# A change to a kernel

A Trainium2 kernel in raw Bass. Each change is traced through the code before it is run; then its result is given, and at the end why.

## The inputs

From the reference program:

~~~python
D_MODEL = 1024
BATCH = 1
SEQ = 256
DEPTH = 1
N_META = 16
POOL_WIDTH = D_MODEL // 2
POOL_WINDOWS = (2, 4, 8, 16)
POOL_GROUP = POOL_WIDTH // len(POOL_WINDOWS)
N_HEADS = 8
HEAD_DIM = 64
ATTN_WIDTH = N_HEADS * HEAD_DIM
Q_BLOCK = 128
RMS_EPS = 1e-6
IN_SIZES = (POOL_WIDTH, POOL_WIDTH, ATTN_WIDTH, ATTN_WIDTH, ATTN_WIDTH, ATTN_WIDTH, N_HEADS, D_MODEL, D_MODEL)
N_IN = 2 * POOL_WIDTH + 4 * ATTN_WIDTH + N_HEADS + 2 * D_MODEL
DEPTH_2 = 2
CHUNK = 64
EPS = 1e-6
N_A_LAYERS = DEPTH_2 // 2
N_B_LAYERS = DEPTH_2 - N_A_LAYERS
A_HEADS = 6
A_HEAD_DIM = 128
A_WIDTH = A_HEADS * A_HEAD_DIM
CONV_K = 4
B_HEADS = 6
QK_NOPE = 128
QK_ROPE = 64
V_HEAD = 128
Q_LORA = 256
KV_LORA = 256
B_WIDTH = B_HEADS * V_HEAD
ROPE_THETA = 10000.0
N_MEM = 256
MEM_HEADS = 4
MEM_HEAD_DIM = 64
MEM_WIDTH = MEM_HEADS * MEM_HEAD_DIM
D_FF = 2816
MIX_WIDTH = A_WIDTH + MEM_WIDTH
A_IN = 4 * A_WIDTH + 2 * A_HEADS + MEM_WIDTH
B_IN = Q_LORA + MEM_WIDTH
_drawn_inputs = setup_inputs
def setup_inputs(seed=0):
    out = dict(first_inputs(seed))
    for name, value in second_inputs(seed + 1).items():
        if name != "x":
            out[name + "_2"] = value
    return out
def setup_inputs(seed=0):
    import zlib
    import numpy as np
    out = dict(_drawn_inputs(seed))
    spreads = {}
    factors = {'norm_g': 4.756,
     'ffn1_norm_2': 4.481,
     'mix_norm_2': 3.507,
     'ffn2_norm_2': 5.605,
     'mem_norm_2': 8.0,
     'a_out_norm_2': 5.469,
     'b_q_norm_2': 8.0,
     'kv_in_norm_2': 8.0,
     'kv_lat_norm_2': 8.0,
     'final_norm_2': 2.814}
    for name, (base, spread) in spreads.items():
        noise = np.random.default_rng([zlib.crc32(name.encode()), seed]).standard_normal(out[name].shape)
        drawn = base * np.exp(spread * noise) if base else spread * noise
        out[name] = __import__('jax').numpy.asarray(drawn.astype(out[name].dtype))
    for name, factor in factors.items():
        out[name] = (out[name] * factor).astype(out[name].dtype)
    return out
~~~

## The kernel

This version passes the check below. Parts that the changes do not touch are left out, as marked.

~~~python
from contextlib import ExitStack
import numpy as np
import concourse.bass as bass
from concourse import mybir
F32 = mybir.dt.float32
F32R = mybir.dt.float32r
I32 = mybir.dt.int32
ALU = mybir.AluOpType
ACT = mybir.ActivationFunctionType
AX = mybir.AxisListType
P = 128
D = 1024
KC = D // P
SEQ = 256
META = 16
TOK = META + SEQ
FF = 2816
FT = FF // P
# ... lines 19 to 23 left out
TWO_PI = 2.0 * np.pi
_PART = round((TWO_PI - 6.28125) * 2 ** 20) / 2 ** 20
TWO_PI_PARTS = (6.28125, _PART, TWO_PI - 6.28125 - _PART)
ROUNDER = 1.5 * 2 ** 23
PI_DOWN = 3.141592502593994
STREAM = [
    ("w_in1", 20, 8), ("w_pool", 1, 2), ("w_up", 4, 8), ("w_out1", 4, 8), ("w_memkv", 4, 8),
# ... lines 31 to 38 stand in the diff
    FIRST_SLAB[_name] = _s
    _s += _n
SLABS = _s
BLOCKS = [b for _, n, b in STREAM for _ in range(n)]
WHERE = [(name, i) for name, n, _ in STREAM for i in range(n)]
RAW = 4
RING = 4
UNIT = 11 * P
def first_unit(name):
    return 2 * FIRST_SLAB[name]
TILES = [
    ("forget", 1), ("in1", 39), ("pool", 4), ("up", 8), ("out1", 8), ("memkv", 8),
# ... lines 51 to 57 stand in the diff
for _name, _n in TILES:
    FIRST_TILE[_name] = _t
    _t += _n
BA_TILE = FIRST_TILE["in_a"] + 3
def in_tile(t):
    return FIRST_TILE["in_a"] + (t if t < 3 else t + 1)
NORMS = [("in1", 8), ("mem", 8), ("end1", 8), ("ffn_a1", 8), ("mix_a", 8), ("ffn_a2", 8),
         ("kv", 8), ("kvlat", 2), ("mix_b", 8), ("ffn_b2", 8), ("end2", 8)]
NORM = {name: n for n, (name, _) in enumerate(NORMS)}
SQ0 = {name: sum(c for _, c in NORMS[:n]) for n, (name, _) in enumerate(NORMS)}
SPLITS = ["in1", "mem", "ffn_a1", "mix_a", "ffn_a2", "ffn_b1", "mix_b", "ffn_b2"]
XG0 = {name: 8 * n for n, name in enumerate(SPLITS)}
GAINS = ["in1", "end1", "mem", "ffn_a1", "mix_a", "ffn_a2", "kv", "ffn_b1", "mix_b", "ffn_b2", "end2"]
GAIN = {name: 8 * n for n, name in enumerate(GAINS)}
# ... lines 72 to 86 left out
K_MASK2 = K_MASK1 + N_MASK1
N_MASK2 = 128 + 256
K_LEV = K_MASK2 + N_MASK2
# ... lines 90 to 97 stand in the diff
FFN_NORM = {"a1": "ffn_a1", "a2": "ffn_a2", "b1": "ffn_b1", "b2": "ffn_b2"}
FFN_THEN = {"a1": "mix_a", "a2": "kv", "b1": "mix_b", "b2": "end2"}
SCALE = {"forget": HD1 ** -0.5, "mem_a": 64 ** -0.5, "mem_b": 64 ** -0.5, "mla": (128 + 64) ** -0.5}
def kind(a):
    return "forget" if a < MEM_A else "mem_a" if a < MEM_B else "mem_b" if a < MLA else "mla"
def copies_before(a):
    return a if a < MEM_A else a + 1
def outputs_before(a):
    return (min(a, MLA) - MEM_A) // 2 + max(a - MLA, 0)
def program(nc, dram, out):
    with ExitStack() as ctx:
        def place(name, at, shape, dtype=F32):
            return (nc.alloc_sbuf_tensor_at(name, list(shape), dtype, offset=at),
                    (at + int(np.prod(shape[1:])) * 4 + 31) // 32 * 32)
        x, at = place("x", (nc.sbuf_base + 31) // 32 * 32, [P, KC, SEQ])
        xg_hi, at = place("xg_hi", at, [P, KC, TOK], F32R)
# ... lines 114 to 116 left out
        w_hi, at = place("w_hi", at, [P, RING, UNIT], F32R)
        w_lo, at = place("w_lo", at, [P, RING, UNIT], F32R)
# ... lines 119 to 127 left out
        cos, at = place("cos", at, [P, SEQ])
        sin, at = place("sin", at, [P, SEQ])
# ... lines 130 to 234 left out
        lat_hi, at = place("lat_hi", at, [P, 2, SEQ], F32R)
        lat_lo, at = place("lat_lo", at, [P, 2, SEQ], F32R)
        rot_s, at_s = place("rot_s", at, [P, 3, SEQ])
# ... lines 238 to 242 left out
        q_nope, at = place("q_nope", at, [P, 6, SEQ])
        q_rope, at = place("q_rope", at, [P, 3, SEQ])
# ... lines 245 to 250 left out
        q_var_c, q_scale, q_neg = small[:, 40:42], small[:, 42:44], small[:, 44:46]
# ... lines 252 to 258 left out
        main = [ctx.enter_context(nc.psum_tensor(f"main{i}", [P, 512], F32)) for i in range(4)]
        side = [ctx.enter_context(nc.psum_tensor(f"side{i}", [P, 512], F32)) for i in range(4)]
        def sem(name):
            return ctx.enter_context(nc.semaphore(name))
        landed = [sem(f"landed{r}") for r in range(RAW)]
        hi_ready, lo_ready = sem("hi_ready"), sem("lo_ready")
        unit_used = sem("unit_used")
        evac = sem("evac")
        par_in, x_in, mem_in, pos_in, wf_in, wba_in, const_in, mask_in = (
            sem(n) for n in ("par_in", "x_in", "mem_in", "pos_in", "wf_in", "wba_in", "const_in", "mask_in"))
# ... lines 269 to 276 stand in the diff
        consts_set, ident_ready = sem("consts_set"), sem("ident_ready")
        small_hi, small_lo, extra_done = sem("small_hi"), sem("small_lo"), sem("extra_done")
        col_ready, col_copied = sem("col_ready"), sem("col_copied")
        f_ready, f_act, c_ready = sem("f_ready"), sem("f_act"), sem("c_ready")
        scores_ready, rowmax_ready, exp_ready = sem("scores_ready"), sem("rowmax_ready"), sem("exp_ready")
# ... lines 282 to 311 left out
        rope_ready = sem("rope_ready")
# ... lines 313 to 316 left out
        def gain(name, m):
            return par[:, GAIN[name] + m:GAIN[name] + m + 1] if isinstance(m, int) else \
                par[:, bass.ds(m + GAIN[name], 1)]
        def piece(tensor, u, b, n=1):
            return tensor[:, u % RING, b * P:(b + n) * P]
# ... lines 322 to 376 left out
        def _(act):
            local = [0]
            def link(ins):
                local[0] += 1
                ins.then_inc(act_chain, 1)
                act.wait_ge(act_chain, local[0])
            def split_hi(u, off=0):
                s = u // 2
                n = BLOCKS[s] * P
                if u % 2 == 0:
                    act.wait_ge(landed[s % RAW], 16 * (s // RAW + 1) + off * 2)
                if u >= RING:
                    act.wait_ge(unit_used, u - RING + 1 + off)
                act.activation(w_hi[:, u % RING, 0:n], raw[:, s % RAW, u % 2, 0:n],
                               ACT.Copy).then_inc(hi_ready, 1)
            def slot(u, off=0):
                if u + RING < 2 * SLABS:
                    split_hi(u + RING, off)
            def square_free(c, off=0):
                if c >= 2:
                    act.wait_ge(acc_done, c - 1 + off)
            def square(src, n, c):
                act.activation(sq[:, c % 2, 0:n], src, ACT.Square).then_inc(sq_ready, 1)
            def scale_hi(dst, src, g):
                act.activation(dst, src, ACT.Copy, scale=g).then_inc(xh_ready, 1)
# ... lines 402 to 407 left out
            def exps(a):
# ... lines 409 to 413 left out
                for t, (c, n) in enumerate(parts):
                    i = 2 * (a % 2) + t
                    act.activation(buf[:, c:c + n], src[:, c:c + n], ACT.Exp, bias=neg_max[:, i:i + 1],
                                   scale=q_scale[:, t:t + 1] if kind(a) == "mla" else SCALE[kind(a)], accum_out=row_sum[:, i:i + 1]).then_inc(exp_ready, 1)
            def copy_pt(a):
                act.wait_ge(pt_ready, a + 1 if kind(a) == "forget" else a + 2)
                if a > 0:
                    act.wait_ge(heads_done, a)
                n = 512 if kind(a).startswith("mem") else 384
                act.activation(probs_t(a)[:, 0:n], side[1][:, 0:n], ACT.Copy).then_inc(pt_copied, 1)
# ... lines 424 to 443 left out
            for u in range(40):
# ... lines 445 to 457 left out
                if u == 7:
                    act.wait_ge(ang_ready, 1)
                    act.activation(cos[:, :], ang[:, :], ACT.Sin).then_inc(trig, 1)
                    act.wait_ge(ang_ready, 2)
                    act.activation(sin[:, :], turn[:, :], ACT.Sin).then_inc(trig, 1)
# ... lines 463 to 507 left out
            for m in range(KC):
                act.wait_ge(sum_done, m + 1)
                act.activation(xg_hi[:, m, 0:SEQ], merged[:, m % 2, :], ACT.Copy).then_inc(merged_hi, 1)
# ... lines 511 to 525 left out
            def residual(m, t, c, name, i, per):
                act.wait_ge(evac, t + m + 1 + i * per)
                row = m if isinstance(i, int) else i * per + m
# ... lines 529 to 535 left out
            def ffn(which):
# ... lines 537 to 541 left out
                def up(t, i=0):
# ... lines 543 to 546 left out
                    row = t if isinstance(i, int) else i * 4 + t
                    act.wait_ge(hid_ready, f * FT + t + 1 + i * 4)
                    act.activation(h_hi[:, row, :], hid[:, t % 2, :], ACT.Copy).then_inc(h_hi_ready, 1)
# ... lines 550 to 555 left out
                last = which == "b2"
# ... lines 557 to 640 left out
            for s in range(23):
# ... lines 642 to 648 left out
                if 3 <= s < 21:
# ... lines 650 to 653 left out
                    act.activation(inv_x[:, n % 2, :], main[n % 2][:, :], ACT.Copy).then_inc(x_copied, 1)
# ... lines 655 to 659 left out
            def new_values(dst, j, seen):
                act.wait_ge(rec_pe, seen)
                act.activation(dst[:, 3 * j:3 * j + 3, :], main[j][:, 0:3 * P], ACT.Copy).then_inc(rec_act, 1)
# ... lines 663 to 686 left out
            act.wait_ge(o_copied, outputs_before(MEM_B))
# ... lines 688 to 703 left out
            for t, tile in enumerate((FIRST_TILE["gu_b0"], FIRST_TILE["gu_b0_up"])):
# ... lines 705 to 710 left out
                act.wait_ge(hid_ready, f * FT + t + 1)
# ... lines 712 to 719 left out
            u0 = first_unit("w_in_b")
            for j in range(2):
                slot(u0 + j)
                act.wait_ge(evac, FIRST_TILE["in_b"] + j + 1)
                act.activation(lat_hi[:, j, :], lat[:, j, :], ACT.Copy, scale=par[:, C_QLAT + j:C_QLAT + j + 1])\
                   .then_inc(lat_hi_ready, 1)
                act.activation(qsq[:, j, :], lat[:, j, :], ACT.Square).then_inc(qsq_ready, 1)
            slot(u0 + 2)
            slot(u0 + 3)
# ... lines 729 to 750 stand in the diff
            for h in range(4):
                split_hi(out0 + 4 + h)
# ... lines 753 to 771 stand in the diff
        def _(dve):
            local = [0]
            def link(ins):
                local[0] += 1
                ins.then_inc(dve_chain, 1)
                dve.wait_ge(dve_chain, local[0])
            def low(dst, src, hi):
                return dve.tensor_tensor(dst, src, hi.bitcast(F32), ALU.subtract)
            def split_lo(u, off=0):
                s = u // 2
                n = BLOCKS[s] * P
                dve.wait_ge(hi_ready, u + 1 + off)
                low(w_lo[:, u % RING, 0:n], raw[:, s % RAW, u % 2, 0:n],
                    w_hi[:, u % RING, 0:n]).then_inc(lo_ready, 1)
            def slot(u, off=0):
                if u + RING - 1 < 2 * SLABS:
                    split_lo(u + RING - 1, off)
            def unit_done(u, off=0):
                dve.wait_ge(unit_used, u + 1 + off)
# ... lines 791 to 795 left out
            def add(n, c, off=0):
# ... lines 797 to 799 left out
                dve.tensor_tensor(acc[:, 0:n], acc[:, 0:n], sq[:, c % 2, 0:n], ALU.add).then_inc(acc_done, 1)
# ... lines 801 to 839 left out
            def normalise(a):
                buf, *parts = score_parts(a)
                i = 2 * (a % 2)
                dve.wait_ge(exp_ready, 2 * a + 2)
                link(dve.reciprocal(row_inv[:, i:i + 2], row_sum[:, i:i + 2]))
                for t, (c, n) in enumerate(parts):
                    dve.tensor_scalar(buf[:, c:c + n], buf[:, c:c + n], row_inv[:, i + t:i + t + 1], None, ALU.mult)\
                       .then_inc(probs_ready, 1)
# ... lines 848 to 866 left out
            dve.wait_ge(extra_done, 1)
            dve.tensor_tensor(lf[:, :], main[0][0:8, 0:TOK], rstd[0:8, 0:TOK], ALU.mult).then_inc(evac, 1)
            dve.wait_ge(evac, 1)
            dve.tensor_scalar(lf[:, :], lf[:, :], par[0:8, C_BF:C_BF + 1], None, ALU.add).then_inc(f_ready, 1)
            split_lo(2)
            def taken(dst, t, scale, rows=P, c=0):
                n = 1
                for s in dst.shape[1:]:
                    n *= s
                return dve.tensor_tensor(dst, main[t % 4][0:rows, c:c + n], scale, ALU.mult)
            for u in range(40):
# ... lines 878 to 917 left out
                elif not 8 <= u < 12:
# ... lines 919 to 928 left out
                    taken(dst, t, scale).then_inc(evac, 1)
# ... lines 930 to 961 left out
            for m in range(KC):
# ... lines 963 to 968 left out
                dve.tensor_tensor(merged[:, m % 2, :], gated[:, m % 2, 0:SEQ], gated[:, m % 2, SEQ:2 * SEQ],
                                  ALU.add).then_inc(sum_done, 1)
# ... lines 971 to 973 left out
                low(xg_lo[:, m, 0:SEQ], merged[:, m % 2, :], xg_hi[:, m, 0:SEQ]).then_inc(merged_split, 1)
# ... lines 975 to 979 left out
            for m in range(KC):
                scale_lo(mem_lo[:, m, :], mem_x[:, m, :], gain("mem", m), mem_hi[:, m, :], XG0["mem"] + m)
                unit_done(first_unit("w_out1") + m)
                dve.tensor_tensor(x[:, m, :], main[(t0 + m) % 4][:, 0:SEQ], x[:, m, :], ALU.add).then_inc(evac, 1)
# ... lines 984 to 995 left out
            for j in range(KC):
# ... lines 997 to 1003 left out
                if part < 2:
                    unit_done(first_unit("w_memkv") + j)
                    taken(mem_k[:, layer, part, :], t0 + j, rstd_mem[:, :]).then_inc(evac, 1)
# ... lines 1007 to 1014 left out
            def residual(m, t, name, alpha, i, per, between=None):
                row = m if isinstance(i, int) else i * per + m
                off = 0 if isinstance(i, int) else i * per
                xm = x[:, row, :]
                dve.scalar_tensor_tensor(xm, main[(t + m) % 4][:, 0:SEQ], alpha, xm, ALU.mult, ALU.add).then_inc(evac, 1)
# ... lines 1020 to 1031 left out
            def ffn(which):
# ... lines 1033 to 1037 left out
                def hidden(t, i=0):
# ... lines 1039 to 1041 left out
                    taken(gate_n[:, t % 2, :], t0 + 2 * t, rstd[:, 0:SEQ]).then_inc(evac, 1)
                    slot(u0 + 2 * t, i * 8)
                    unit_done(u0 + 2 * t + 1, i * 8)
                    taken(hid[:, t % 2, :], t0 + 2 * t + 1, rstd[:, 0:SEQ]).then_inc(evac, 1)
# ... lines 1046 to 1107 left out
            for t in range(26):
                if t == 3:
                    dve.wait_ge(extra_done, 2)
                    taken(ba[:, :], BA_TILE, rstd[0:38, 0:SEQ], 38).then_inc(evac, 1)
# ... lines 1112 to 1115 left out
                if t < 18:
                    if t >= 2:
                        dve.wait_ge(conv_done, t - 1)
                    taken(cx[:, t % 2, 3:3 + SEQ], in_tile(t), rstd[:, 0:SEQ]).then_inc(evac, 1)
# ... lines 1120 to 1206 left out
            dve.scalar_tensor_tensor(o_sum, side[3][:, 0:12].rearrange("p (c h) -> p c h", c=2), 1.0 / DK, q_eps,
                                     ALU.mult, ALU.add).then_inc(og_dve, 1)
# ... lines 1209 to 1233 left out
            for j in range(2):
                unit_done(u0 + j)
                taken(c_kv[:, j, :], t0 + j, rstd[:, 0:SEQ]).then_inc(evac, 1)
# ... lines 1237 to 1242 left out
            taken(rot_k[:, 0, :], t0, rstd[:, 0:SEQ]).then_inc(evac, 1)
            u0, f = first_unit("w_gu_b0"), FFNS.index("b1")
            for t, tile in enumerate((FIRST_TILE["gu_b0"], FIRST_TILE["gu_b0_up"])):
                unit_done(u0 + 2 * t)
                taken(gate_n[:, t, :], tile, rstd[:, 0:SEQ]).then_inc(evac, 1)
# ... lines 1248 to 1254 left out
                taken(hid[:, t, :], tile + 1, rstd[:, 0:SEQ]).then_inc(evac, 1)
                dve.wait_ge(silu_ready, f * FT + t + 1)
# ... lines 1257 to 1259 left out
                dve.wait_ge(hid_ready, f * FT + t + 1)
                dve.wait_ge(h_hi_ready, f * FT + t + 1)
                low(h_lo[:, t, :], hid[:, t, :], h_hi[:, t, :]).then_inc(h_ready, 1)
                if t == 0:
# ... lines 1264 to 1266 left out
                    dve.wait_ge(extra_done, 3)
                    dve.tensor_tensor(rot_k[:, 0, :], rot_k[:, 0, :], cos[:, :], ALU.mult)
                    taken(rot_k[:, 1, :], FIRST_TILE["krot"], sin[:, :]).then_inc(evac, 1)
# ... lines 1270 to 1272 left out
                    ins.then_inc(rope_ready, 1)
            t0, u0 = FIRST_TILE["knope"], first_unit("w_knope")
            for j in range(2):
                unit_done(u0 + j)
                for h in range(3 * j, 3 * j + 3):
                    dve.tensor_copy(k_nope[:, h, :], main[(t0 + h) % 4][:, 0:SEQ]).then_inc(evac, 1)
# ... lines 1279 to 1282 left out
            for i in range(4):
                c, n = (0, 512) if i % 2 == 0 else (512, 256)
                dve.tensor_copy(v_mla[:, i // 2, c:c + n], main[(t0 + i) % 4][:, 0:n]).then_inc(evac, 1)
# ... lines 1286 to 1288 left out
            t0, u0 = FIRST_TILE["in_b"], first_unit("w_in_b")
            for j in range(2):
                unit_done(u0 + j)
                taken(lat[:, j, :], t0 + j, rstd[:, 0:SEQ]).then_inc(evac, 1)
                slot(u0 + j)
                dve.wait_ge(lat_hi_ready, 2 + j)
                dve.scalar_tensor_tensor(lat_lo[:, j, :], lat[:, j, :], par[:, C_QLAT + j:C_QLAT + j + 1],
                                         lat_hi[:, j, :].bitcast(F32), ALU.mult, ALU.subtract).then_inc(lat_ready, 1)
            for j in range(2):
                unit_done(u0 + 2 + j)
                for i, half in enumerate((slice(0, 64), slice(64, P))):
                    ins = dve.tensor_tensor(qm_b[half, 2 * j + i, :], main[(t0 + 2 + j) % 4][half, 0:SEQ],
                                            rstd[half, 0:SEQ], ALU.mult)
                ins.then_inc(evac, 1)
                slot(u0 + 2 + j)
            dve.wait_ge(q_summed, 1)
# ... lines 1305 to 1373 stand in the diff
                dve.scalar_tensor_tensor(x[:, m, :], x[:, m, :], gain("end2", m), rstd[:, 0:SEQ], ALU.mult, ALU.mult)\
                   .then_inc(out_ready, 1)
        @block.gpsimd
        def _(gp):
            done = 0
            def link(ins):
                nonlocal done
                done += 1
                ins.then_inc(pool_chain, 1)
                gp.wait_ge(pool_chain, done)
# ... lines 1384 to 1388 left out
            link(gp.tensor_copy(turns4[:, 0, :], pos[:, :]))
            link(gp.tensor_scalar(angle, turns4[:, 0, :], par[:, C_INV:C_INV + 1], None, ALU.mult))
            for dst, quarter in ((ang, 0.25), (turn, 0.0)):
                link(gp.tensor_scalar(turns, angle, 1.0 / TWO_PI, quarter, ALU.mult, ALU.add))
                link(gp.tensor_scalar(turns, turns, ROUNDER, None, ALU.add))
                link(gp.tensor_scalar(turns, turns, -ROUNDER, None, ALU.add))
# ... lines 1395 to 1461 left out
            for s in range(21):
# ... lines 1463 to 1470 left out
                gp.tensor_tensor(inv_c[:, s % 2, :].rearrange("p (n i) -> p n i", n=4), n_lo[:, 4 * g:4 * g + 4, :],
                                 mask.unsqueeze(1).to_broadcast([P, 4, P]), ALU.mult).then_inc(c_masked, 1)
# ... lines 1473 to 1475 left out
            gp.memset(k_rope[64:P, 0, :], 0.0).then_inc(cleared, 1)
            gp.memset(k_rope[0:64, 1, :], 0.0).then_inc(cleared, 1)
            gp.wait_ge(evac, FIRST_TILE["in_b"] + 1)
            gp.memset(qm_b[64:P, :, :].rearrange("p (g i) n -> p g i n", i=2)[:, :, 0, :], 0.0).then_inc(cleared, 1)
            gp.memset(qm_b[0:64, :, :].rearrange("p (g i) n -> p g i n", i=2)[:, :, 1, :], 0.0).then_inc(cleared, 1)
# ... lines 1481 to 1486 stand in the diff
                    gp.wait_ge(acc_clear, NORM["ffn_b2"] + 1)
                gp.wait_ge(sq_ready, c + 1)
                gp.wait_ge(acc_done, c)
                gp.tensor_tensor(acc[:, 0:SEQ], acc[:, 0:SEQ], sq[:, c % 2, 0:SEQ], ALU.add).then_inc(acc_done, 1)
        @block.tensor
        def _(pe):
            def bank_of(t, off=0):
                if t >= 4:
                    pe.wait_ge(evac, t - 3 + off)
                return main[t % 4]
            def triple(dst, a_hi, a_lo, b_hi, b_lo, first, last):
                pe.matmul(dst, a_hi, b_hi, start=first, stop=False)
                pe.matmul(dst, a_lo, b_hi, start=False, stop=False)
                return pe.matmul(dst, a_hi, b_lo, start=False, stop=last)
            def unit_begin(u, off=0):
                pe.wait_ge(lo_ready, u + 1 + off)
            def unit_end(ins):
                ins.then_inc(unit_used, 1)
            def project(u, dst, hi, lo, off=0, first=None, ready=xg_ready):
                unit_begin(u, off)
# ... lines 1507 to 1510 left out
                unit_end(ins)
            xs_hi, xs_lo = xg_hi[:, :, 0:SEQ], xg_lo[:, :, 0:SEQ]
            def norm_sum(name, n=SEQ):
                pe.wait_ge(acc_done, SQ0[name] + dict(NORMS)[name])
# ... lines 1515 to 1517 left out
            def scores(a):
                last = a - 2 if a >= MEM_A else a - 1
                if a == MEM_A:
                    pe.wait_ge(turn_copied, 18)
                if a == MEM_B:
                    pe.wait_ge(cleared, 4)
                if a == MEM_B + 1:
                    pe.wait_ge(root_ready, NORM["mix_b"] + 1)
                if last >= 0 and kind(last).startswith("mem"):
                    pe.wait_ge(exp_ready, 2 * last + 2)
                elif last >= 0:
                    pe.wait_ge(rowmax_ready, last + 1)
                which, (_, *parts) = kind(a), score_parts(a)
                for t, (c, n) in enumerate(parts):
# ... lines 1532 to 1537 stand in the diff
                        ins = pe.matmul(dst, qz[:, a, q], k1[:, a // 2, 0:n], start=True, stop=True)
                    elif which == "mem_a":
                        h = a - MEM_A
                        r = slice(64 * (h % 2), 64 * (h % 2) + 64)
                        ins = pe.matmul(dst, qm_a[r, h // 2, q], mem_k[r, 0, h // 2, :], start=True, stop=True)
                    else:
                        h = a - MEM_B
                        ins = pe.matmul(dst, qm_b[:, h, q], mem_k[:, 1, h // 2, :], start=True, stop=True)
                ins.then_inc(scores_ready, 1)
            def turn_probs(a):
                pe.wait_ge(probs_ready, 2 * a + 2)
                if a > 0:
                    pe.wait_ge(pt_copied, copies_before(a))
                buf, *parts = score_parts(a)
                for key, keys, first, bank, col, _ in key_blocks(a):
                    for t in range(first, 2):
                        c = parts[t][0] + key
                        ins = pe.transpose(bank[0:keys, col + (t - first) * P:col + (t - first + 1) * P],
                                           buf[:, c:c + keys], ident)
                ins.then_inc(pt_ready, 1)
            def outputs(a):
                pe.wait_ge(pt_copied, copies_before(a + 1))
                which = kind(a)
                if which == "mem_a" and a % 2 == 0 and a > MEM_A:
                    pe.wait_ge(o_copied, outputs_before(a))
                if a == MEM_B:
                    pe.wait_ge(q_var, 1)
                if a == MEM_B + 2:
                    pe.wait_ge(cat_ready, 5)
                if which == "mla":
                    pe.wait_ge(cat_ready, 6 + a - MLA)
                blocks = key_blocks(a)
                width = P if which == "mla" else 64
                r = 0 if which == "mla" else 64 * (a % 2)
                for n, (key, keys, first, _, _, col) in enumerate(blocks):
                    if which == "mla":
                        v = v_mla[:, key // P, (a - MLA) * P:(a - MLA + 1) * P]
                    else:
                        h, layer = (a - MEM_A, 0) if which == "mem_a" else (a - MEM_B, 1)
                        v = mem_v[:, layer, key // P, h * 64:h * 64 + 64]
                    q = (2 - first) * P
                    ins = pe.matmul(side[2][r:r + width, SEQ + first * P:2 * SEQ], v, probs_t(a)[0:keys, col:col + q],
                                    start=n == 0, stop=n == len(blocks) - 1)
                ins.then_inc(heads_done, 1)
# ... lines 1582 to 1613 left out
            ins.then_inc(extra_done, 1)
# ... lines 1615 to 1659 left out
            for j in range(2):
                banks = [bank_of(t0 + g) for g in (2 * j, 2 * j + 1)]
# ... lines 1662 to 1697 left out
            for layer in range(2):
# ... lines 1699 to 1705 left out
                banks = [bank_of(t + i) for i in range(2)]
# ... lines 1707 to 1715 left out
            def ffn(which):
# ... lines 1717 to 1728 left out
                with pe.Fori(0, 2) as i:
                    for m in range(4):
                        bank = bank_of(t0 + m, i * 4)
                        for j in range(2):
                            u = u0 + 2 * m + j
                            pe.wait_ge(h_ready, f * FT + FT // 2 * (j + 1))
# ... lines 1735 to 1754 left out
            for t in range(26):
# ... lines 1756 to 1758 left out
                if t == 2:
# ... lines 1760 to 1765 left out
                    ins.then_inc(extra_done, 1)
# ... lines 1767 to 1854 left out
            def each(banks, parts, waits):
# ... lines 1856 to 1919 left out
            def rotate(t, src, ready):
                bank = bank_of(t)
                pe.wait_ge(evac, ready)
                pe.matmul(bank[:, 0:SEQ], rot, src, start=True, stop=True).then_inc(extra_done, 1)
            def three_tiles(u, t, hi, lo):
                banks = [bank_of(t + i) for i in range(3)]
                unit_begin(u)
                for i, bank in enumerate(banks):
                    for k in range(2):
                        ins = triple(bank[:, 0:SEQ], piece(w_hi, u, 2 * i + k), piece(w_lo, u, 2 * i + k),
                                     hi[:, k, :], lo[:, k, :], k == 0, k == 1)
                unit_end(ins)
# ... lines 1932 to 1943 left out
            banks = [bank_of(t0 + i) for i in range(4)]
            for k in range(2):
                unit_begin(u0 + k)
                for i, bank in enumerate(banks):
                    b, n = (0, 4) if i % 2 == 0 else (4, 2)
                    tok = slice(i // 2 * P, (i // 2 + 1) * P)
                    ins = triple(bank[:, 0:n * P], c_hi[:, k, tok], c_lo[:, k, tok],
                                 piece(w_hi, u0 + k, b, n), piece(w_lo, u0 + k, b, n), k == 0, k == 1)
                unit_end(ins)
            ffn("b1")
            t0, u0 = FIRST_TILE["in_b"], first_unit("w_in_b")
            for j in range(4):
                project(u0 + j, bank_of(t0 + j)[:, 0:SEQ], xs_hi, xs_lo, 0, XG0["mix_b"] if j == 0 else None)
                if j == 0:
                    norm_sum("mix_b")
            pe.wait_ge(qsq_ready, 2)
            for t in range(2):
                for j in range(2):
                    ins = pe.matmul(side[2][:, t:t + 1], qsq[:, j, t * P:(t + 1) * P], ones[:, 0:1],
# ... lines 1963 to 1982 stand in the diff
                          skip_group_check=True)
                return pe.matmul(out_tile[m], piece(w_hi, u, b), cat_lo_b[:, k, :], start=False, stop=last,
                                 skip_group_check=True)
            def out_row(n, half):
                if half == 0:
                    unit_begin(out0 + n)
                    pe.wait_ge(cat_ready, 5 + n)
                for m in range(4 * half, 4 * half + 4):
                    if n == 0 and m % 2 == 0:
                        bank_of(FIRST_TILE["out_b"] + m // 2)
                    ins = out_block(out0 + n, m, OUT_ROWS[n], m)
# ... lines 1994 to 2056 stand in the diff
    u = np.stack([np.asarray(v, np.float32) for v in units])
    n, p, c = u.shape
    return np.ascontiguousarray(u.reshape(n // 2, 2, p, c).transpose(0, 2, 1, 3))
def _rows(w):
# ... lines 2061 to 2064 left out
def _gain(g):
    return np.asarray(g, np.float32).reshape(-1, P).T
def _features(a):
    return np.ascontiguousarray(a.reshape(a.shape[0], -1, P).transpose(2, 1, 0))
def _constants():
    c = np.zeros((P, N_CONST), np.float32)
    c[:, K_ID:K_ID + P] = np.eye(P)
# ... lines 2072 to 2090 left out
def _layout(v):
# ... lines 2092 to 2101 left out
    a["w_out1"] = _units(_columns(v["w_out"][0], 0, KC))
# ... lines 2103 to 2105 left out
    a["w_memkv"] = _units(kv)
    for which, gu, down in (("a1", v["ffn1_w_gu_2"][0], v["ffn1_w_down_2"][0]),
# ... lines 2108 to 2110 left out
        g, u = _columns(gu, 0, FT), _columns(gu, FF, FT)
        pairs = [t for pair in zip(g, u) for t in pair]
        if FFN_FIRST[which]:
            a["w_gu_b0"] = _units(pairs[:2 * FFN_FIRST[which]])
        a["w_gu_" + which] = _units(pairs[2 * FFN_FIRST[which]:])
        a["w_down_" + which] = _units([_rows(down[j * (FF // 2):(j + 1) * (FF // 2), P * m:P * (m + 1)])
                                       for m in range(KC) for j in range(2)])
    w = v["a_w_in_2"][0]
    a["w_in_a"] = _units(_columns(w, 768, 6) + _columns(w, 0, 6) + _columns(w, 1536, 6)
                         + _columns(w, 3084, 2) + _columns(w, 2304, 6))
# ... lines 2121 to 2129 stand in the diff
    a["w_krope"] = _units([_rows(rope[j * 512:(j + 1) * 512]) for j in range(2)])
    ukv, uq = v["w_ukv_2"], v["b_w_uq_2"][0]
    a["w_knope"] = _units([np.concatenate([_rows(ukv[:, h * 256:h * 256 + P]) for h in range(3 * j, 3 * j + 3)], 1)
                           for j in range(2)])
    a["w_vmla"] = _units([np.concatenate([ukv[k * P:(k + 1) * P, h * 256 + P:h * 256 + 2 * P] for h in range(6)], 1)
                          for k in range(2)])
    a["w_qnope"] = _units([np.concatenate([_rows(uq[:, h * 192:h * 192 + P]) for h in range(3 * j, 3 * j + 3)], 1)
                           for j in range(2)])
    rope = np.concatenate([_rows(np.concatenate([uq[:, h * 192 + P:(h + 1) * 192] for h in (2 * j, 2 * j + 1)], 1))
                           for j in range(3)], 1)
    a["w_qrope"] = _units([rope[:, 0:3 * P], rope[:, 3 * P:]])
    a["w_in_b"] = _units(_columns(v["b_w_in_2"][0], 0, 4))
    a["x0"] = _features(np.concatenate([v["meta_tokens"], v["x"][0]], 0))
# ... lines 2143 to 2145 left out
    par = np.zeros((P, N_PARAM), np.float32)
    gains = {"in1": v["norm_g"][0], "end1": v["final_norm_g"], "mem": v["mem_norm_2"], "ffn_a1": v["ffn1_norm_2"][0],
             "mix_a": v["mix_norm_2"][0], "ffn_a2": v["ffn2_norm_2"][0], "kv": v["kv_in_norm_2"],
             "ffn_b1": v["ffn1_norm_2"][1], "mix_b": v["mix_norm_2"][1], "ffn_b2": v["ffn2_norm_2"][1],
# ... lines 2150 to 2155 left out
        first = (768, 0, 1536)[t // 6] + t % 6 * P
# ... lines 2157 to 2188 left out
~~~

## The check

Each version is built for the chip and then run in the instruction-level simulator with its race detector on. The run must end, and the outputs must be finite and agree with the reference within bounds. A version can fail by a data race, a semaphore race, a deadlock, NaN or inf, wrong values, a read of memory that it has not written, or a refusal by the build. The simulator fills memory that was never written with NaN and refuses most reads of bytes that still belong to an earlier tile.

## Change 1, to the kernel above

~~~diff
--- before.py
+++ after.py
@@ -31,8 +31,8 @@
     ("w_gu_a1", FT, 8), ("w_down_a1", 8, 11), ("w_in_a", 13, 8), ("w_out_a", 4, 8),
     ("w_gu_a2", FT, 8), ("w_down_a2", 8, 11),
     ("w_lat", 1, 8), ("w_krope", 1, 4), ("w_gu_b0", 2, 8), ("w_knope", 1, 6), ("w_vmla", 1, 6),
-    ("w_gu_b1", FT - 2, 8), ("w_down_b1", 8, 11), ("w_in_b", 2, 8), ("w_qnope", 1, 6),
-    ("w_qrope", 1, 3), ("w_out_b", 4, 8), ("w_gu_b2", FT, 8), ("w_down_b2", 8, 11),
+    ("w_gu_b1", FT - 2, 8), ("w_down_b1", 8, 11), ("w_in_b", 2, 8), ("w_qrope", 1, 3),
+    ("w_qnope", 1, 6), ("w_out_b", 4, 8), ("w_gu_b2", FT, 8), ("w_down_b2", 8, 11),
 ]
 FIRST_SLAB, _s = {}, 0
 for _name, _n, _b in STREAM:
@@ -51,7 +51,7 @@
     ("gu_a1", 44), ("down_a1", 8), ("in_a", 27),
     ("out_a", 8), ("gu_a2", 44), ("down_a2", 8),
     ("lat", 2), ("krope", 1), ("gu_b0", 2), ("krot", 1), ("gu_b0_up", 2), ("knope", 6), ("vmla", 4),
-    ("gu_b1", 40), ("down_b1", 8), ("in_b", 4), ("qnope", 6), ("qrope", 3), ("qrot", 3),
+    ("gu_b1", 40), ("down_b1", 8), ("in_b", 4), ("qrope", 3), ("qnope_first", 3), ("qrot", 3), ("qnope_last", 3),
     ("out_b", 4), ("gu_b2", 44), ("down_b2", 8),
 ]
 FIRST_TILE, _t = {}, 0
@@ -90,8 +90,8 @@
 K_CAUS = K_LEV + 7 * P
 K_BLK = K_CAUS + P
 N_CONST = K_BLK + 8
-OUT_ROWS = (6, 7, 0, 1)
-OUT_BLOCKS = ((0, 2), (1, 2), (0, 3), (1, 3), (0, 4), (1, 4), (0, 5), (1, 5))
+OUT_ROWS = (6, 7, 0, 1, 2, 3)
+OUT_LAST = (4, 5)
 FORGET, MEM_A, MEM_B, MLA, HEADS = 0, 8, 12, 16, 22
 FFN_FIRST = {"a1": 0, "a2": 0, "b1": 2, "b2": 0}
 FFNS = ["a1", "a2", "b1", "b2"]
@@ -269,8 +269,8 @@
         x0_in = [sem("x0_in0"), sem("x0_in1")]
         sq_ready, acc_clear, acc_done = sem("sq_ready"), sem("acc_clear"), sem("acc_done")
         xh_ready, xg_ready = sem("xh_ready"), sem("xg_ready")
-        qsq_ready, q_summed, q_var, q_scaled, cleared = (
-            sem(n) for n in ("qsq_ready", "q_summed", "q_var", "q_scaled", "cleared"))
+        qsq_ready, q_summed, q_var, q_scaled, cleared, pair_done, rope_cos = (
+            sem(n) for n in ("qsq_ready", "q_summed", "q_var", "q_scaled", "cleared", "pair_done", "rope_cos"))
         xk_half, xk_ready = sem("xk_half"), sem("xk_ready")
         ss_ready, root_ready, rstd_ready = sem("ss_ready"), sem("root_ready"), sem("rstd_ready")
         dve_chain, act_chain, pool_chain = sem("dve_chain"), sem("act_chain"), sem("pool_chain")
@@ -729,22 +729,22 @@
             def cat_hi(k, done):
                 act.wait_ge(heads_done, done)
                 act.activation(cat_hi_b[:, k, :], side[2][:, SEQ:2 * SEQ], ACT.Copy).then_inc(cat_hi_ready, 1)
-            q0, out0 = first_unit("w_qnope"), first_unit("w_out_b")
+            r0, out0 = first_unit("w_qrope"), first_unit("w_out_b")
+            slot(r0)
             exps(MEM_B)
-            slot(q0)
+            slot(r0 + 1)
             exps(MEM_B + 1)
             copy_pt(MEM_B)
-            slot(q0 + 1)
+            slot(r0 + 2)
             exps(MEM_B + 2)
             copy_pt(MEM_B + 1)
-            slot(q0 + 2)
+            slot(r0 + 3)
             exps(MEM_B + 3)
+            cat_hi(6, MEM_B + 2)
             copy_pt(MEM_B + 2)
-            slot(q0 + 3)
-            cat_hi(6, MEM_B + 2)
-            copy_pt(MEM_B + 3)
             act.wait_ge(q_scaled, 1)
             exps(MLA)
+            copy_pt(MEM_B + 3)
             exps(MLA + 1)
             cat_hi(7, MEM_B + 4)
             copy_pt(MLA)
@@ -753,19 +753,25 @@
                 exps(MLA + 2 + h)
                 cat_hi(h, MLA + 1 + h)
                 copy_pt(MLA + 1 + h)
+            split_hi(out0 + 8)
             cat_hi(4, MLA + 5)
             copy_pt(MLA + 5)
             cat_hi(5, MLA + 6)
-            for j in range(4):
-                act.wait_ge(evac, FIRST_TILE["out_b"] + j + 1)
-                for m in (2 * j, 2 * j + 1):
-                    scale_hi(xg_hi[:, m, 0:SEQ], x[:, m, :], gain("ffn_b2", m))
-                    square_free(SQ0["ffn_b2"] + m)
-                    square(x[:, m, :], SEQ, SQ0["ffn_b2"] + m)
-                if j == 1:
-                    split_hi(out0 + 8)
-            for j in range(1, 4):
-                split_hi(out0 + 8 + j)
+            split_hi(out0 + 9)
+            def row_hi(m):
+                act.wait_ge(evac, FIRST_TILE["out_b"] + m // 2 + 1)
+                scale_hi(xg_hi[:, m, 0:SEQ], x[:, m, :], gain("ffn_b2", m))
+            def row_square(m):
+                square_free(SQ0["ffn_b2"] + m)
+                square(x[:, m, :], SEQ, SQ0["ffn_b2"] + m)
+            for m in range(KC):
+                row_hi(m)
+                if m >= 3:
+                    row_square(m - 3)
+            split_hi(out0 + 10)
+            for m in range(5, KC):
+                row_square(m)
+            split_hi(out0 + 11)
             ffn("b2")
             root_of("end2", SEQ)
         @block.vector
@@ -1305,69 +1311,80 @@
             dve.tensor_scalar(q_var_c, side[2][:, 0:2], 1.0 / (256 * SCALE["mla"] ** 2), EPS / SCALE["mla"] ** 2,
                               ALU.mult, ALU.add).then_inc(q_var, 1)
             def queries(j):
-                unit_done(q0 + j)
-                for h in range(3 * j, 3 * j + 3):
-                    dve.tensor_copy(q_nope[:, h, :], main[(FIRST_TILE["qnope"] + h) % 4][:, 0:SEQ]).then_inc(evac, 1)
-                slot(q0 + j)
+                unit_done(first_unit("w_qnope") + j)
+                for i in range(3):
+                    dve.tensor_copy(q_nope[:, 3 * j + i, :],
+                                    main[(FIRST_TILE[("qnope_first", "qnope_last")[j]] + i) % 4][:, 0:SEQ])\
+                       .then_inc(evac, 1)
             def rotary(j):
-                unit_done(q0 + 2 + j)
+                unit_done(r0 + j)
                 for i in ((0,), (1, 2))[j]:
                     dve.tensor_copy(q_rope[:, i, :], main[(FIRST_TILE["qrope"] + i) % 4][:, 0:SEQ]).then_inc(evac, 1)
-                slot(q0 + 2 + j)
             def cat_lo(k, ready):
                 dve.wait_ge(cat_hi_ready, ready)
                 low(cat_lo_b[:, k, :], side[2][:, SEQ:2 * SEQ], cat_hi_b[:, k, :]).then_inc(cat_ready, 1)
-            q0, out0 = first_unit("w_qnope"), first_unit("w_out_b")
-            queries(0)
+            r0, out0 = first_unit("w_qrope"), first_unit("w_out_b")
+            split_lo(r0 + 3)
+            rotary(0)
             row_maxima(MEM_B)
+            rotary(1)
             row_maxima(MEM_B + 1)
             normalise(MEM_B)
-            queries(1)
+            split_lo(out0)
+            queries(0)
             row_maxima(MEM_B + 2)
             normalise(MEM_B + 1)
-            rotary(0)
+            t = FIRST_TILE["qrot"]
+            for i in range(3):
+                dve.wait_ge(extra_done, 4 + i)
+                taken(rot_s[:, i, :], t + i, sin[:, :]).then_inc(evac, 1)
+            dve.wait_ge(q_scaled, 1)
+            link(dve.tensor_scalar(q_neg, q_scale, -1.0, None, ALU.mult))
+            normalise(MEM_B + 2)
+            queries(1)
             row_maxima(MEM_B + 3)
-            rotary(1)
-            normalise(MEM_B + 2)
+            split_lo(out0 + 1)
             cat_lo(6, 5)
             normalise(MEM_B + 3)
-            t = FIRST_TILE["qrot"]
-            dve.wait_ge(extra_done, 6)
-            dve.tensor_tensor(q_rope[:, :, :], q_rope[:, :, :], cos[:, :].unsqueeze(1).to_broadcast([P, 3, SEQ]),
-                              ALU.mult)
-            for i in range(3):
-                taken(rot_s[:, i, :], t + i, sin[:, :]).then_inc(evac, 1)
-            dve.wait_ge(evac, t + 3)
-            dve.tensor_tensor(q_rope[:, :, :], q_rope[:, :, :], rot_s[:, :, :], ALU.add).then_inc(rope_ready, 1)
-            dve.wait_ge(q_scaled, 1)
-            link(dve.tensor_scalar(q_neg, q_scale, -1.0, None, ALU.mult))
             row_maxima(MLA)
+            split_lo(out0 + 2)
+            normalise(MLA)
             row_maxima(MLA + 1)
-            normalise(MLA)
             cat_lo(7, 6)
             for h in range(4):
                 split_lo(out0 + 3 + h)
+                normalise(MLA + 1 + h)
                 row_maxima(MLA + 2 + h)
-                normalise(MLA + 1 + h)
                 cat_lo(h, 7 + h)
             normalise(MLA + 5)
+            split_lo(out0 + 7)
             cat_lo(4, 11)
-            split_lo(out0 + 7)
+            split_lo(out0 + 8)
             cat_lo(5, 12)
             begin_norm("ffn_b2")
+            split_lo(out0 + 9)
             t0 = FIRST_TILE["out_b"]
-            for j in range(4):
-                unit_done(out0 + 4 + j)
+            def pair_add(j):
+                if j % 2 == 0:
+                    dve.wait_ge(pair_done, j // 2 + 1)
+                else:
+                    unit_done(out0 + 6 + j // 2)
                 pair = x[:, 2 * j:2 * j + 2, :]
                 dve.tensor_tensor(pair, main[(t0 + j) % 4][:, :].rearrange("p (m n) -> p m n", m=2), pair,
                                   ALU.add).then_inc(evac, 1)
+            def pair_lo(j):
                 dve.wait_ge(evac, t0 + j + 1)
                 for m in (2 * j, 2 * j + 1):
                     scale_lo(xg_lo[:, m, 0:SEQ], x[:, m, :], gain("ffn_b2", m), xg_hi[:, m, 0:SEQ], XG0["ffn_b2"] + m)
-                if j == 1:
-                    split_lo(out0 + 8)
-            for j in range(1, 3):
-                split_lo(out0 + 8 + j)
+            pair_add(0)
+            pair_add(1)
+            pair_lo(0)
+            pair_add(2)
+            pair_lo(1)
+            pair_add(3)
+            pair_lo(2)
+            pair_lo(3)
+            split_lo(out0 + 10)
             ffn("b2")
             make_rstd("end2", rstd, SEQ)
             for m in range(KC):
@@ -1481,6 +1498,12 @@
             gp.wait_ge(cleared, 4)
             gp.wait_ge(q_var, 1)
             gp.tensor_tensor(q_scale, q_var_c, half_c.to_broadcast([P, 2]), ALU.pow).then_inc(q_scaled, 1)
+            gp.wait_ge(extra_done, 6)
+            gp.tensor_tensor(q_rope[:, :, :], q_rope[:, :, :], cos[:, :].unsqueeze(1).to_broadcast([P, 3, SEQ]),
+                             ALU.mult).then_inc(rope_cos, 1)
+            gp.wait_ge(evac, FIRST_TILE["qrot"] + 3)
+            gp.wait_ge(rope_cos, 1)
+            gp.tensor_tensor(q_rope[:, :, :], q_rope[:, :, :], rot_s[:, :, :], ALU.add).then_inc(rope_ready, 1)
             for m in range(KC):
                 c = SQ0["ffn_b2"] + m
                 if m == 0:
@@ -1532,6 +1555,8 @@
                     dst, q = score_bank(a)[:, c:c + n], slice(t * P, (t + 1) * P)
                     if which == "mla":
                         h = a - MLA
+                        if t == 0:
+                            pe.wait_ge(evac, FIRST_TILE[("qnope_first", "qnope_last")[h // 3]] + h % 3 + 1)
                         pe.matmul(dst, q_nope[:, h, q], k_nope[:, h, 0:n], start=True, stop=False)
                         ins = pe.matmul(dst, q_rope[:, h // 2, q], k_rope[:, h % 2, 0:n], start=False, stop=True)
                     elif which == "forget":
@@ -1963,20 +1988,21 @@
                                     start=j == 0, stop=j == 1)
             ins.then_inc(q_summed, 1)
             def queries(j):
-                three_tiles(first_unit("w_qnope") + j, FIRST_TILE["qnope"] + 3 * j, lat_hi, lat_lo)
+                three_tiles(first_unit("w_qnope") + j, FIRST_TILE[("qnope_first", "qnope_last")[j]], lat_hi, lat_lo)
             def rotary(j):
                 u, t = first_unit("w_qrope") + j, FIRST_TILE["qrope"]
-                banks = [bank_of(t + i) for i in range(3)]
                 unit_begin(u)
                 for b in range(3):
                     i, k = (3 * j + b) // 2, (3 * j + b) % 2
-                    ins = triple(banks[i][:, 0:SEQ], piece(w_hi, u, b), piece(w_lo, u, b),
+                    if k == 0:
+                        bank_of(t + i)
+                    ins = triple(main[(t + i) % 4][:, 0:SEQ], piece(w_hi, u, b), piece(w_lo, u, b),
                                  lat_hi[:, k, :], lat_lo[:, k, :], k == 0, k == 1)
                 unit_end(ins)
             out0 = first_unit("w_out_b")
             out_tile = [main[(FIRST_TILE["out_b"] + m // 2) % 4][:, m % 2 * SEQ:(m % 2 + 1) * SEQ] for m in range(KC)]
             def out_block(u, b, k, m):
-                first, last = k == OUT_ROWS[0] and m % 2 == 0, k == OUT_BLOCKS[-1][1]
+                first, last = k == OUT_ROWS[0] and m % 2 == 0, k == OUT_LAST[-1]
                 pe.matmul(out_tile[m], piece(w_hi, u, b), cat_hi_b[:, k, :], start=first, stop=False,
                           skip_group_check=True)
                 pe.matmul(out_tile[m], piece(w_lo, u, b), cat_hi_b[:, k, :], start=False, stop=False,
@@ -1994,63 +2020,58 @@
                 if half == 1:
                     unit_end(ins)
             def out_pair(j, k):
-                if k == OUT_BLOCKS[0][1]:
-                    unit_begin(out0 + 4 + j)
+                if j % 2 == 0 and k == OUT_LAST[0]:
+                    unit_begin(out0 + 6 + j // 2)
                 pe.wait_ge(cat_ready, 7 + k)
-                for b, (i, row) in enumerate(OUT_BLOCKS):
-                    if row == k:
-                        ins = out_block(out0 + 4 + j, b, k, 2 * j + i)
-                if k == OUT_BLOCKS[-1][1]:
-                    unit_end(ins)
+                for m in (2 * j, 2 * j + 1):
+                    ins = out_block(out0 + 6 + j // 2, 2 * (m % 4) + OUT_LAST.index(k), k, m)
+                if k == OUT_LAST[-1]:
+                    if j % 2 == 0:
+                        ins.then_inc(pair_done, 1)
+                    else:
+                        unit_end(ins)
             pe.wait_ge(lat_ready, 3)
+            rotary(0)
+            scores(MEM_B)
+            rotary(1)
+            scores(MEM_B + 1)
             queries(0)
-            scores(MEM_B)
-            scores(MEM_B + 1)
-            queries(1)
             turn_probs(MEM_B)
             scores(MEM_B + 2)
-            rotary(0)
+            for i in range(3):
+                rotate(FIRST_TILE["qrot"] + i, q_rope[:, i, :], FIRST_TILE["qrope"] + i + 1)
             outputs(MEM_B)
             turn_probs(MEM_B + 1)
+            queries(1)
             scores(MEM_B + 3)
-            rotary(1)
             outputs(MEM_B + 1)
             turn_probs(MEM_B + 2)
-            for i in range(3):
-                rotate(FIRST_TILE["qrot"] + i, q_rope[:, i, :], FIRST_TILE["qrope"] + i + 1)
+            pe.wait_ge(rope_ready, 2)
+            scores(MLA)
+            out_row(0, 0)
             outputs(MEM_B + 2)
             turn_probs(MEM_B + 3)
-            out_row(0, 0)
-            pe.wait_ge(rope_ready, 2)
-            scores(MLA)
             scores(MLA + 1)
+            out_row(0, 1)
             outputs(MEM_B + 3)
             turn_probs(MLA)
-            for n in range(3):
-                out_row(n, 1)
+            for n in range(4):
+                scores(MLA + 2 + n)
                 out_row(n + 1, 0)
-                scores(MLA + 2 + n)
                 outputs(MLA + n)
                 turn_probs(MLA + 1 + n)
-            out_row(3, 1)
-            out_pair(0, 2)
-            scores(MLA + 5)
-            outputs(MLA + 3)
-            turn_probs(MLA + 4)
-            out_pair(1, 2)
-            out_pair(0, 3)
-            out_pair(1, 3)
+                out_row(n + 1, 1)
+            out_row(5, 0)
             outputs(MLA + 4)
             turn_probs(MLA + 5)
-            out_pair(2, 2)
-            out_pair(2, 3)
+            out_row(5, 1)
             outputs(MLA + 5)
             for j in range(3):
                 out_pair(j, 4)
             for j in range(3):
                 out_pair(j, 5)
-            for k in range(2, 6):
-                out_pair(3, k)
+            out_pair(3, 4)
+            out_pair(3, 5)
             ffn("b2")
             norm_sum("end2")
 def _units(units):
@@ -2121,9 +2142,9 @@
     a["w_out_a"] = _units(_columns(v["w_out_2"][0], 0, KC))
     w = v["w_out_2"][1]
     rows = [w[P * k:P * (k + 1)] for k in OUT_ROWS]
-    pairs = [np.concatenate([w[P * k:P * (k + 1), P * (2 * j + i):P * (2 * j + i + 1)] for i, k in OUT_BLOCKS], 1)
-             for j in range(4)]
-    a["w_out_b"] = _units(rows + pairs)
+    rest = [np.concatenate([w[P * k:P * (k + 1), P * m:P * (m + 1)] for m in range(4 * j, 4 * j + 4)
+                            for k in OUT_LAST], 1) for j in range(2)]
+    a["w_out_b"] = _units(rows + rest)
     dkv = v["w_dkv_2"]
     a["w_lat"] = _units(_columns(dkv, 0, 2))
     rope = np.concatenate([dkv[:, 256:320]] * 2, 1)
~~~

### Trace

1. The diff, hunk by hunk.
- `STREAM`, `TILES`: w_qrope moves ahead of w_qnope. Tiles become qrope 3, qnope_first 3, qrot 3, qnope_last 3. With q = FIRST_TILE["qrope"] they are q, q+3, q+6, q+9; out_b stays at q+12.
- `OUT_ROWS`/`OUT_LAST`: six row units and two further units of w_out_b.
- Semaphores `pair_done` and `rope_cos` are new.
- ACT: slots, exps, copies and the ffn_b2 split/square order change.
- DVE: rotary, queries, rot_s, normalise/row_maxima order, and pair adds change.
- GpSimd: takes the two q_rope operations and the `rope_ready` increment.
- PE `scores`: an evac wait for q_nope is added.
- PE `rotary`: `bank_of` moves inside the loop; the `out_pair` and PE orders change.
- `_layout`: `rest` replaces `pairs`.

2. Units. in_b has two slabs, so u0..u0+3; r0 = u0+4; qnope is r0+2, r0+3; out0 = r0+4. DVE `slot(u)` does `split_lo(u + 3)`, so in_b ends with r0+2. Then come r0+3, out0, out0+1, out0+2, out0+3..6, out0+7..10, unbroken. ACT ends in_b at r0+3, then out0..out0+3, out0+4..7, out0+8..11. Closed.

3. Tile order. DVE evacuates rotary(0) (q), rotary(1) (q+1, q+2), queries(0), three `taken(rot_s...)`, queries(1), then pair_add. That matches the table, so evac values mean the intended tiles. `rotary` blocks: j=0 gives (0,0),(0,1),(1,0); j=1 gives (1,1),(2,0),(2,1). All six are covered, and each bank is opened at k == 0.

4. w_out_b. 6 rows + 2 = 8 units = 4 slabs. `rest` orders m within a half and then k, giving block 2*(m%4)+index, as `out_block` is called. `cat_ready` 7+k is 11 and 12, the counts after `cat_lo(4,11)` and `cat_lo(5,12)`. Closed.

5. q_rope on GpSimd. `gp.wait_ge(extra_done, 6)` follows all three rotates, each of which waited for its evac, so the DVE writes and PE reads come before. `evac` at qrot+3 orders rot_s; `rope_cos` orders the two Pool instructions. All operands are SBUF. The Trainium skill's PSUM page forbids Pool PSUM access, and none occurs. PE waits for `rope_ready` 2 before scores(MLA). Closed.

6. Does the PE stream hang? At queries(1), `bank_of(q+11)` needs evac q+8, two rot_s takes, which DVE issues before its queries(1). scores(MLA) needs exp_ready of MEM_B+2, which ACT issues before needing scores(MLA). In the tail loop, n=0: split_hi(out0+4) needs out0 used, which out_row(0,1) gives earlier. n=3: out_row(4,0) needs lo_ready out0+5, from DVE h=2. split_hi(out0+10) needs unit out0+6, ended by out_pair(1,5), and no PE instruction up to there waits on it. No cycle is seen.

7. Pair adds. `pair_done` is 1 after out_pair(0,5) and 2 after out_pair(2,5); pairs 1 and 3 use unit_used. Each pair has its own bank, so a DVE read does not meet a PE write. row_hi(4) needs pair_add(2), which needs xh for rows 0 and 1 only. Closed.

8. What did the removed first `queries(0)` order? Previously it opened three banks before anything else: `banks = [bank_of(t + i) for i in range(3)]`. With the first tile q = in_b+4, `bank_of(t)` waits for evac t−3, so the last wait was evac q−1 = in_b+3. scores(MEM_B) followed it. It reads `qm_b[:, h, q]`, h = 0.

9. Who writes qm_b head 0? DVE, at in_b j=0 of the second loop: `dve.tensor_tensor(qm_b[half, 2 * j + i, :], ...)`, for half 0 and head 0, then head 1, and `ins.then_inc(evac, 1)`. That increment takes evac to in_b+3. The removed order therefore supplied exactly the needed wait.

10. Does the new order supply it? PE now runs `pe.wait_ge(lat_ready, 3)`, rotary(0), scores(MEM_B). rotary(0) has `bank_of(q)` (evac q−3 = in_b+1) and, at b=2, `bank_of(q+1)` (evac q−2 = in_b+2). in_b+2 counts only the two lat tiles. It stops one short of in_b+3.

11. Can another wait close it?
- `unit_begin(r0)`: lo_ready r0+1, i.e. split_lo(r0), issued by `slot(u0 + 1)` in the lat loop, ahead of the qm_b writes.
- `lat_ready`: incremented on lat_lo, also ahead of them.
- `a == MEM_B: pe.wait_ge(cleared, 4)`: Pool memsets the other halves after evac in_b+1 only.
- `exp_ready` for last = MEM_B−2: an earlier ACT result.
- The earlier `qsq_ready` 2 comes from ACT after lat.
- The new evac wait in `scores` sits in the mla branch only.

None follows the DVE write of qm_b head 0. The body of `scores` is complete in the printed lines; `score_bank` only names the bank.

12. Extent. rotary(1) has `bank_of(q+2)`, evac in_b+3, so scores(MEM_B+1) is ordered. queries(0) starts with `bank_of(q+3)`, evac in_b+4, so heads 2 and 3 are ordered. Only the matmul of MEM_B against the head 0 write lies open. The engines are independent, and the Trainium skill's architecture overview says they synchronise only through semaphores, so the likely timing of nine matmuls against two DVE operations orders nothing.

13. Forecast. The single fault met is the PE read of `qm_b[:, 0, :]` in scores(MEM_B) with no wait reaching evac in_b+3. It is missing on every schedule, so the race detector should report it. Stale or wrong values would be only a consequence. The other moved reads close on the lines quoted above, apart from buffer aliases in lines left out.

Verdict before the run: it fails with a data race (chance of passing: 4 in 100).

### Result

The version failed with a data race.

~~~text
RaceCondition: Single-core race (core 0)
READ(qm_b_162) without proper synchronization with prior op WRITE(qm_b_162) which is DVE instruction #1125, but this READ is only synchronized with DVE instructions through #1124.
Prior Instruction I-5332 : DVE TensorTensor wait:S[unit_used]>=291 out=[dt.float32@qm_b_162_set:[[1024, 64], [1, 256]]] in=[dt.float32@main3_set:[[512, 64], [1, 256]], dt.float32@rstd_58_set:[[272, 64], [1, 256]]] op=AluOpType.mult 
Current Instruction I-11358 :  PE Matmult wait:S[exp_ready]>=22 out=[dt.float32@side0_set:[[512, 128], [1, 256]]] in=[dt.float32@mem_k_62_set+512:[[1024, 128], [1, 256]], dt.float32@qm_b_162_set:[[1024, 128], [1, 128]]] start_tensor_calc=True stop_tensor_calc=True tile_size=(128, 128) tile_position=(0, 0) 
~~~

## Trying a fix

Steps 9 to 11 found this: the write is DVE #1125, `qm_b` head 0, lower half, behind `unit_used` >= 291; the read is PE I-11358, behind `exp_ready` >= 22, known only through #1124. The patch puts the missing `evac` wait at its reader.

~~~diff
--- before.py
+++ after.py
@@ -1545,4 +1545,5 @@
                 if a == MEM_B:
                     pe.wait_ge(cleared, 4)
+                    pe.wait_ge(evac, FIRST_TILE["in_b"] + 3)
                 if a == MEM_B + 1:
                     pe.wait_ge(root_ready, NORM["mix_b"] + 1)
~~~

The third in_b increment sits on the head 1 write, behind the head 0 write in the same DVE queue, so the new wait orders both. DVE reaches it from in_b work that PE has already issued, so no cycle arises. Heads 2 and 3 stay ordered by `bank_of` in `queries(0)`. The remaining risk is a second fault hidden until now: a buffer alias of `rot_s`, now written earlier, or a count in lines left out. Passing is likely. Chance of passing: 86 in 100.

The patched version passed the check.

The pass confirms that this was the race reported and that no second fault of the check lay behind it; the patched version was not run on a chip. The patch cures the fault. It gives up only the overlap of `scores(MEM_B)` with the head 1 write, whose increment both heads share. Heads 2 and 3 still lean on `bank_of` in `queries(0)`; their wait could stand at the reader too.

## Why change 1 failed

The rule, from the architecture overview of the Trainium skill: engines run independently, and only semaphores order them. A read of what another engine wrote needs a wait for an increment that comes only once the write is complete.

Before the change `queries(0)` opened three banks ahead of `scores(MEM_B)`, and the third opening waited for evac in_b+3 as a side effect.

A chip could read head 0 early and score it wrongly; how often was not measured.

The trace in hindsight. The forecast was right. Steps 8 to 10 decided it, and step 11 ruled out the other waits.

Step 6 is false in one place: "out_row(4,0) needs lo_ready out0+5, from DVE h=2". The loop does `split_lo(out0 + 3 + h)`, so unit out0+4, which brings lo_ready to out0+5, comes from h=1. The finding does not depend on it.

The patched version passed, which settles for the simulator the doubts on deadlock, tile order, `w_out_b` packing, pair adds and the aliases in left-out lines, the earlier `rot_s` writes included.

To carry over. When a reorder moves or removes waits ahead of a read, those inside helpers such as `bank_of` included, check for each operand that a remaining wait reaches an increment that follows its write. Here that means to recount the highest evac value still waited for.
